# A change to a kernel

A Trainium2 kernel in Tile for eight cores. Each change is traced through the code before it is run; then its result is given, and at the end why.

## The inputs

From the reference program:

~~~python
D_MODEL = 1024
BATCH = 1
SEQ = 2048
DEPTH = 2
DEC_BATCH = 1
DEC_SEQ = 256
PAST_LEN = 128
N_MIXERS = 2
N_ATTN_LAYERS = (DEPTH + 1) // 2
N_FNET_LAYERS = DEPTH // 2
DA_HEADS = 8
DA_HEAD_DIM = D_MODEL // DA_HEADS // 2
DA_V_DIM = 2 * DA_HEAD_DIM
FN_GROUPS = 8
FN_GROUP_DIM = D_MODEL // FN_GROUPS
Q_BLOCK = 128
EPS = 1e-6
SUBLN_EPS = 1e-5
LAMBDA_STD = 0.1
kernel_name = "diffattn_fnet_interleaved_encoder"
_drawn_inputs = setup_float32
def setup_float32(seed: int = 0) -> dict:
    key = jax.random.key(0)
    ks = jax.random.split(key, 16)
    D = D_MODEL
    na, nf = N_ATTN_LAYERS, N_FNET_LAYERS
    nrm = jax.random.normal
    return {
        "x_prompt": nrm(ks[0], (BATCH, SEQ, D), jnp.float32),
        "x_sample": nrm(ks[1], (DEC_BATCH, DEC_SEQ, D), jnp.float32),
        "attn_norm": 1.0 + 0.01 * nrm(ks[2], (na, D), jnp.float32),
        "attn_w_in": nrm(ks[3], (na, D, 4 * D), jnp.float32) * D ** -0.5,
        "attn_lambda_q1": LAMBDA_STD * nrm(ks[4], (na, DA_HEAD_DIM), jnp.float32),
        "attn_lambda_k1": LAMBDA_STD * nrm(ks[5], (na, DA_HEAD_DIM), jnp.float32),
        "attn_lambda_q2": LAMBDA_STD * nrm(ks[6], (na, DA_HEAD_DIM), jnp.float32),
        "attn_lambda_k2": LAMBDA_STD * nrm(ks[7], (na, DA_HEAD_DIM), jnp.float32),
        "attn_subln": 1.0 + 0.01 * nrm(ks[8], (na, DA_V_DIM), jnp.float32),
        "attn_w_out": nrm(ks[9], (na, D, D), jnp.float32) * D ** -0.5,
        "fnet_norm": 1.0 + 0.01 * nrm(ks[10], (nf, D), jnp.float32),
        "fnet_w_in": nrm(ks[11], (nf, D, 2 * D), jnp.float32) * D ** -0.5,
        "fnet_w_out": nrm(ks[12], (nf, D, D), jnp.float32) * D ** -0.5,
        "final_norm": 1.0 + 0.01 * nrm(ks[13], (D,), jnp.float32),
    }
def setup_float32(seed=0):
    import zlib
    import numpy as np
    out = dict(_drawn_inputs(seed))
    spreads = {}
    factors = {'attn_norm': 5.878,
     'attn_lambda_k1': 3.78,
     'attn_lambda_q2': 3.988,
     'attn_subln': 8.0,
     'fnet_norm': 8.0,
     'final_norm': 5.483}
    for name, (base, spread) in spreads.items():
        noise = np.random.default_rng([zlib.crc32(name.encode()), seed]).standard_normal(out[name].shape)
        drawn = base * np.exp(spread * noise) if base else spread * noise
        out[name] = __import__('jax').numpy.asarray(drawn.astype(out[name].dtype))
    for name, factor in factors.items():
        out[name] = (out[name] * factor).astype(out[name].dtype)
    return out
def setup_inputs():
    return {k: jnp.asarray(v).astype(jnp.bfloat16) for k, v in setup_float32(0).items()}
~~~

## The kernel

This version passes the check below.

~~~python
import numpy as np
import concourse.bass as bass
from concourse import mybir
from concourse.libnrt import PhysicalAddress
from concourse.replica_groups import logical_to_physical_core_id, get_dma_mask_from_physical
F32, F16, BF = mybir.dt.float32, mybir.dt.float16, mybir.dt.bfloat16
ALU = mybir.AluOpType
AF = mybir.ActivationFunctionType
GROUPS = [list(range(8))]
S = 2048
SS = 256
T = S + SS
D = 1024
KT = 8
OWN = 288
def input_shard_spec():
    return {}
def _tables():
    k2 = np.arange(128)
    ang = 2 * np.pi * np.outer(k2, k2) / 128
    cs = np.concatenate([np.cos(ang), np.sin(ang)], 1) / 16.0
    csn = np.stack([cs, -cs], 1)
    s = np.arange(1024)
    m = np.arange(512)
    ae = 2 * np.pi * (np.outer(s, 2 * m) % 2048) / 2048
    ao = 2 * np.pi * (np.outer(s, 2 * m + 1) % 2048) / 2048
    df = np.stack([np.cos(ae), np.sin(ae), np.cos(ao), np.sin(ao)], 1) / 64.0
    df = df.reshape(8, 128, 4, 512).transpose(1, 0, 2, 3)
    ny = ((-1.0) ** np.arange(128) / 64.0).reshape(128, 1)
    s2 = np.arange(256)
    a2 = 2 * np.pi * (np.outer(s2, s2) % 256) / 256
    sc = 8.0 / np.sqrt(256.0 * 128.0)
    ds = np.stack([np.cos(a2), -np.sin(a2)], 1) * sc
    ds = ds.reshape(2, 128, 2, 256).transpose(1, 0, 2, 3)
    slopes = np.repeat((8.0 * 2.0 ** -(np.arange(8) + 1.0))[:, None], 128, 1)[:, :, None]
    f16 = lambda a: np.ascontiguousarray(a).astype(np.float16)
    return dict(csn=f16(csn), df=f16(df), ny=f16(ny), ds=f16(ds),
                slopes=np.ascontiguousarray(slopes).astype(np.float32),
                idh=np.eye(128, dtype=np.float16),
                m32=np.ascontiguousarray((np.arange(128)[:, None] % 32 == np.arange(128)[None, :] % 32) / 1024.0).astype(np.float32))
def kernel(tc, ins, outs):
    nc = tc.nc
    ENG = mybir.EngineType
    with tc.manual_schedule(engines={ENG.PE, ENG.DVE, ENG.Activation, ENG.SP, ENG.Pool}):
        _body(tc, ins, outs)
def _body(tc, ins, outs):
    nc = tc.nc
    from contextlib import ExitStack
    ENG = mybir.EngineType
    tb = {k: nc.inline_tensor(v, name="tab_" + k) for k, v in _tables().items()}
    PSUM = bass.MemoryType.PSUM
    xp, xs = ins["x_prompt"], ins["x_sample"]
    w_in = ins["attn_w_in"]
    pid_a = nc.scalar.partition_id()
    pid_g = nc.gpsimd.partition_id()
    def after(dma, inst, reason):
        tc.add_manual_dep(dma.ins, inst.ins.name, mybir.DependencyInfo(mybir.DependencyClass.Sync, mybir.DependencyReason.DATA), reason=reason)
    def opened(outs_, sems):
        x = tc.collective(replica_groups=GROUPS, shared_outs=outs_, sems=sems)
        return x, x.__enter__()
    def a2a(cc, k, dst, src):
        inc = cc.remote_dma_broadcast_einops(dst[:], src[:], remote_sem=cc.sems[k], rearrange="R P S F -> S P R F")
        cc.wait_inc(cc.sems[k], inc, acquire=[dst[:]])
    with ExitStack() as es, nc.allow_non_contiguous_dma(reason="small loads"):
        per = es.enter_context(tc.sbuf_pool(name="per", bufs=1))
        att = es.enter_context(tc.sbuf_pool(name="att", bufs=1))
        ones_bf = per.tile([128, 128], BF, name="ones_bf")
        nc.vector.memset(ones_bf[:], 1.0)
        ones_f = per.tile([128, 128], F32, name="ones_f")
        nc.vector.memset(ones_f[:], 1.0)
        nhalf = per.tile([128, 18], F32, name="nhalf")
        nc.vector.memset(nhalf[:], -0.5)
        epsx = per.tile([128, 1], F32, name="epsx")
        nc.vector.memset(epsx[:], 1e-6)
        idh = per.tile([128, 128], F16, name="idh")
        idb = per.tile([128, 128], BF, name="idb")
        qT = att.tile([128, T], F16, name="qT")
        kT = att.tile([128, T], F16, name="kT")
        V = att.tile([128, 18, 129], F16, name="V")
        zg = att.tile([128, 18, 128], F16, name="zg")
        bias = att.tile([128, 3968], F16, name="bias")
        xown = per.tile([128, KT, OWN], BF, name="xown")
        slope = per.tile([128, 1], F32, name="slope")
        neglam = per.tile([128, 1], F32, name="neglam")
        gsub = per.tile([128, 1], F32, name="gsub")
        gf = per.tile([128, KT], F32, name="gf")
        gab = per.tile([128, KT], BF, name="gab")
        gfb = per.tile([128, KT], BF, name="gfb")
        gsb = per.tile([128, 1], BF, name="gsb")
        lamv = per.tile([128, 4, 64], BF, name="lamv")
        rc = per.tile([128, 18], F32, name="rc")
        rch = per.tile([128, 18], F32, name="rch")
        rsS = per.tile([128, SS], F32, name="rsS")
        send1 = per.tile([128, 8, OWN], F16, name="send1")
        xw = es.enter_context(tc.sbuf_pool(name="xw", bufs=1))
        xT = xw.tile([128, KT, T], BF, name="xT")
        wg = xw.tile([128, KT, 4, 128], F16, name="wg")
        late = es.enter_context(tc.sbuf_pool(name="late", bufs=1, reuse_waits="tile"))
        wo = late.tile([128, KT, D], BF, name="wo")
        wo_src = ins["attn_w_out"][0].rearrange("(t p) c -> p t c", p=128)
        wi_src = ins["fnet_w_in"][0].rearrange("(t p) c -> p t c", p=128)
        with tc.tile_pool(name="aps", bufs=1, space=PSUM) as ap, tc.sbuf_pool(name="atw", bufs=1, reuse_waits="tile") as aw:
            big = lambda: ap.tile([128, 1024], F32, name="sp", bufs=3)
            bank = lambda shape=(128, 512), dt=F32: ap.tile(list(shape), dt, name="ob", bufs=2)
            rs = aw.tile([128, S], F32, name="rs")
            def load_w(eng, pid, j):
                wb = aw.tile([128, KT, 128], BF, name="wb%d" % j, tag="ost", bufs=2)
                eng.dma_start(out=wb[:], in_=w_in[0, :, bass.ds(pid * 128 + j * 1024, 128)].rearrange("(t p) c -> p t c", p=128))
                return wb
            wbs = {}
            nc.gpsimd.dma_start(out=slope[:], in_=tb["slopes"][bass.ds(pid_g, 1), :, :].rearrange("a p o -> (a p) o"))
            nc.scalar.dma_start(out=gab[:], in_=ins["attn_norm"][0].rearrange("(t p) -> p t", p=128))
            for j in (1, 0):
                wbs[j] = load_w(nc.scalar, pid_a, j)
            nc.scalar.preload_act_table_set("natural_log_exp_and_others")
            for o, n in ((0, 256), (256, 256), (512, 512), (1024, 512), (1536, 512)):
                nc.sync.dma_start(out=xT[:, :, o:o + n], in_=xp[0, o:o + n, :], transpose=True)
            pid_s = nc.sync.partition_id()
            wbs[2] = load_w(nc.sync, pid_s, 2)
            nc.sync.dma_start(out=xT[:, :, 2048:2304], in_=xs[0], transpose=True)
            wbs[3] = load_w(nc.sync, pid_s, 3)
            for i, nm in enumerate(("attn_lambda_q1", "attn_lambda_k1", "attn_lambda_q2", "attn_lambda_k2")):
                nc.sync.dma_start(out=lamv[:, i, :], in_=ins[nm][0:1, :].to_broadcast([128, 64]))
            nc.sync.dma_start(out=gsb[:], in_=ins["attn_subln"].rearrange("o p -> p o"))
            nc.sync.dma_start(out=idh[:], in_=tb["idh"][:])
            nc.sync.dma_start(out=gfb[:], in_=ins["fnet_norm"][0].rearrange("(t p) -> p t", p=128))
            bm = aw.tile([128, 2, 128], F16, name="bm", tag="y", bufs=2)
            nc.gpsimd.iota(bm[:, 0], pattern=[[-1, 128]], base=0, channel_multiplier=1, allow_small_or_imprecise_dtypes=True)
            nc.gpsimd.iota(bm[:, 1], pattern=[[1, 128]], base=0, channel_multiplier=-1, allow_small_or_imprecise_dtypes=True)
            nc.gpsimd.iota(bias[:, 0:1920], pattern=[[-1, 1920]], base=1920, channel_multiplier=1, allow_small_or_imprecise_dtypes=True)
            nc.gpsimd.iota(bias[:, 2048:3968], pattern=[[1, 1920]], base=128, channel_multiplier=-1, allow_small_or_imprecise_dtypes=True)
            nc.vector.tensor_tensor(bias[:, 1920:2048], bm[:, 0], bm[:, 1], op=ALU.max)
            nc.gpsimd.memset(V[:, :, 128:129], 1.0)
            warm = aw.tile([128, 512], BF, name="warm", tag="sqj", bufs=2)
            nc.vector.memset(warm[:], 0.0)
            wp = bank()
            for i in range(9):
                nc.tensor.matmul(wp[:], ones_bf[:], warm[:], start=True, stop=True)
            kq0, k2, k3 = big(), big(), big()
            kp = [kq0[:, 0:512], None, k2[:, 0:512], k3[:, 0:512]]
            qp0 = kq0[:, 512:1024]
            sqs = {}
            sss = {}
            def proj(out, j, o, n, ts=range(KT)):
                for t in ts:
                    nc.tensor.matmul(out, wg[:, t, j, :], xT[:, t, o:o + n], start=t == 0, stop=t == KT - 1)
            def fold_w(eng, j):
                eng.tensor_mul(wg[:, :, j, :], wbs[j][:], gab[:].unsqueeze(2).to_broadcast([128, KT, 128]))
            def squares(ci, o, n, tags=("pt", "pt")):
                if n == 512:
                    lo, hi = [aw.tile([128, 4, 512], BF, name="sq%d" % i, tag=tags[i], bufs=7 if tags[i] == "pt" else 3) for i in range(2)]
                else:
                    sq = aw.tile([128, KT, n], BF, name="sqS", tag="p", bufs=3)
                    lo, hi = sq[:, 0:4, :], sq[:, 4:8, :]
                nc.vector.tensor_mul(lo[:, 0:4, :], xT[:, 0:4, o:o + n], xT[:, 0:4, o:o + n])
                nc.scalar.activation(hi[:, 0:3, :], xT[:, 4:7, o:o + n], AF.Square)
                nc.gpsimd.tensor_mul(hi[:, 3, :], xT[:, 7, o:o + n], xT[:, 7, o:o + n])
                nc.vector.tensor_add(lo[:, 0:4, :], lo[:, 0:4, :], hi[:, 0:4, :])
                sqs[ci] = lo
            def rsqrt(out, ps):
                nc.scalar.activation(out, ps, AF.Ln, scale=1.0 / D, bias=epsx[:, 0:1])
                nc.scalar.activation(out, out, AF.Exp, scale=-0.5)
            def rstd(ci, n, out):
                ss = bank()
                for t in range(4):
                    nc.tensor.matmul(ss[:, :n], ones_bf[:], sqs[ci][:, t, :], start=t == 0, stop=t == 3)
                return lambda: rsqrt(out, ss[:, :n])
            def columns(b0, nb):
                sc = bank((128, 16))
                for b in range(nb):
                    ci, o = (b0 + b) // 4, 128 * ((b0 + b) % 4)
                    for t in range(4):
                        nc.tensor.matmul(sc[:, b:b + 1], sqs[ci][:, t, o:o + 128], ones_bf[:, 0:1], start=t == 0, stop=t == 3)
                def act():
                    rsqrt(rc[:, b0:b0 + nb], sc[:, :nb])
                    nc.gpsimd.tensor_scalar(rch[:, b0:b0 + nb], rc[:, b0:b0 + nb], scalar1=0.5, scalar2=None, op0=ALU.mult)
                return act
            def k_out(ci, ps, n=512, r=None):
                o = 512 * ci
                nc.vector.tensor_mul(kT[:, o:o + n], ps, rs[:, o:o + n] if r is None else r)
            def q_out(ci, ps, n=512, r=None):
                o = 512 * ci
                nc.vector.scalar_tensor_tensor(qT[:, o:o + n], ps, -1.0, rs[:, o:o + n] if r is None else r, op0=ALU.mult, op1=ALU.mult)
            rsl = lambda ci: rs[:, 512 * ci:512 * ci + 512]
            fold_w(nc.vector, 1)
            nc.vector.tensor_scalar(bias[:], bias[:], scalar1=slope[:, 0:1], scalar2=None, op0=ALU.mult)
            fold_w(nc.gpsimd, 0)
            for h in (0, 256):
                proj(kq0[:, h:h + 256], 1, h, 256)
                proj(kq0[:, 512 + h:768 + h], 0, h, 256)
            squares(0, 0, 512)
            act = rstd(0, 512, rsl(0))
            squares(1, 512, 512)
            act()
            kp[1] = bank()[:]
            proj(kp[1], 1, 512, 512)
            act = rstd(1, 512, rsl(1))
            k_out(0, kp[0])
            q_out(0, qp0)
            act()
            k_out(1, kp[1])
            squares(2, 1024, 512)
            proj(kp[2], 1, 1024, 512)
            qp1 = bank()[:]
            proj(qp1, 0, 512, 512)
            q_out(1, qp1)
            act = rstd(2, 512, rsl(2))
            squares(3, 1536, 512, ("pt", "p"))
            act()
            proj(kp[3], 1, 1536, 512)
            col = columns(0, 8)
            act3 = rstd(3, 512, rsl(3))
            col()
            fold_w(nc.vector, 2)
            k_out(2, kp[2])
            def scores(t, c):
                sps = [big(), big()]
                for h in (0, 512):
                    for m in range(2):
                        k0 = c * 1024 + h
                        nc.tensor.matmul(sps[m][:, h:h + 512], qT[64 * m:64 * m + 64, t * 128:t * 128 + 128],
                                         kT[64 * m:64 * m + 64, k0:k0 + 512], start=True, stop=True)
                return sps
            PT, OS, SB, MX, ost = {}, {}, {}, {}, {}
            groups = [[0, 1, 2, 3], [4, 5, 6, 7], [8, 9, 10], [16, 17], [11, 12, 13], [14], [15]]
            group_of = {t: g for g in groups for t in g}
            TAIL = (11, 14, 15)
            def ttr(t, c, m, sp):
                if t not in SB:
                    SB[t] = [aw.tile([128, 2048], F32, name="sb", bufs=4) for _ in range(2)]
                    MX[t] = aw.tile([128, 2, 2], F32, name="mx", bufs=4)
                mx = MX[t]
                bo = 1920 - 128 * t + c * 1024
                nc.vector.tensor_tensor_reduce(
                    out=SB[t][m][:, c * 1024:c * 1024 + 1024], in0=sp[:], in1=bias[:, bo:bo + 1024], scale=0.125,
                    scalar=3e38 if c == 0 else mx[:, m, 0:1], op0=ALU.add, op1=ALU.min, accum_out=mx[:, m, c:c + 1])
            def softmax(t, m, split=1):
                p = aw.tile([128, 2048], F16, name="p", bufs=3)
                pt = aw.tile([128, 16, 128], F16, name="pt", bufs=7)
                n = 2048 // split
                for i in range(split):
                    nc.scalar.activation(p[:, n * i:n * i + n], SB[t][m][:, n * i:n * i + n], AF.Exp, scale=-1.0, bias=MX[t][:, m, 1:2])
                    nc.sync.dma_start_transpose(out=pt[:, 16 // split * i:16 // split * (i + 1), :], in_=p[:, n * i:n * i + n])
                PT[t, m] = pt
            events = {}
            def later(n, f):
                events.setdefault(half[0] + n, []).append(f)
            half = [0]
            pend = []
            def evac(f):
                if False:
                    pend.append(f)
                else:
                    f()
            def vz_units(kind, blks):
                hold = {}
                nb, b0 = len(blks), blks[0]
                j = 2 if kind == "v" else 3
                def unit(i):
                    if i == 0:
                        hold["ps"] = bank((128, 2, 128))
                    b = blks[i]
                    for t in range(KT):
                        nc.tensor.matmul(hold["ps"][:, i, :], xT[:, t, b * 128:b * 128 + 128], wg[:, t, j, :], start=t == 0, stop=t == KT - 1)
                    if i == nb - 1:
                        evac(drain)
                def drain():
                    ps = hold["ps"]
                    if kind == "v":
                        nc.vector.tensor_mul(V[:, b0:b0 + nb, 0:128], ps[:, :nb], rc[:, b0:b0 + nb].unsqueeze(2).to_broadcast([128, nb, 128]))
                        return
                    raw = aw.tile([128, 2, 128], F32, name="raw", bufs=4)
                    nc.scalar.copy(raw[:, :nb], ps[:, :nb])
                    sc = rc[:, b0:b0 + nb].unsqueeze(2).to_broadcast([128, nb, 128])
                    th = aw.tile([128, 2, 128], F16, name="th", bufs=3)
                    for k in range(nb):
                        nc.scalar.activation(th[:, k], ps[:, k], AF.Tanh, scale=rch[:, b0 + k:b0 + k + 1])
                    def rest():
                        nc.gpsimd.tensor_mul(raw[:, :nb], raw[:, :nb], sc)
                        nc.gpsimd.tensor_mul(th[:, :nb], th[:, :nb], raw[:, :nb])
                        nc.gpsimd.tensor_add(zg[:, b0:b0 + nb], th[:, :nb], raw[:, :nb])
                    later(1, rest)
                return lambda: [unit(i) for i in range(nb)]
            def q_units(ci):
                def unit(h):
                    ps = bank((128, 256))
                    o = 512 * ci + 256 * h
                    proj(ps[:], 0, o, 256)
                    evac(lambda: nc.vector.scalar_tensor_tensor(qT[:, o:o + 256], ps[:], -1.0, rs[:, o:o + 256], op0=ALU.mult, op1=ALU.mult))
                return [lambda: unit(0), lambda: unit(1)]
            def sample_kq_units():
                def u2():
                    ps = bank((128, 256))
                    proj(ps[:], 1, 2048, 256)
                    evac(lambda: k_out(4, ps[:], 256, rsS[:]))
                def u3():
                    ps = bank((128, 256))
                    proj(ps[:], 0, 2048, 256)
                    evac(lambda: q_out(4, ps[:], 256, rsS[:]))
                return [u2, u3]
            def pv_units(t):
                def mk(m, k0):
                    def f():
                        if m == 0 and k0 == 0:
                            OS[t] = bank((128, 2, 129))
                        for kb in range(k0, k0 + 8):
                            nc.tensor.matmul(OS[t][:, m, :], PT[t, m][:, kb, :], V[:, kb, :], start=kb == 0, stop=kb == 15)
                        if m == 1 and k0 == 8:
                            pv_done(t)
                    return f
                return [mk(m, k0) for m in range(2) for k0 in (0, 8)]
            def pv_done(t):
                g = group_of[t]
                if t in (14, 15):
                    group_done(g, OS[t][:].unsqueeze(1))
                    return
                def drain():
                    if t == g[0]:
                        ost[g[0]] = aw.tile([128, 4, 2, 129], F32, name="ost", bufs=2)
                    nc.scalar.copy(ost[g[0]][:, t - g[0]], OS[t][:])
                    if t == g[-1]:
                        group_done(g, ost[g[0]])
                evac(drain)
            def group_done(g, O):
                n = len(g)
                hold = {}
                zb = zg[:, g[0]:g[0] + n]
                def c1():
                    r = aw.tile([128, 4, 2], F32, name="r", bufs=2)
                    nc.vector.reciprocal(r[:, :n], O[:, :n, :, 128])
                    nc.vector.tensor_scalar(r[:, :n, 1], r[:, :n, 1], scalar1=neglam[:, 0:1], scalar2=None, op0=ALU.mult)
                    dd = aw.tile([128, 4, 128], F32, name="dd", bufs=2)
                    if g[0] in TAIL:
                        for i in range(n):
                            nc.vector.tensor_scalar(dd[:, i], O[:, i, 0, 0:128], scalar1=r[:, i, 0:1], scalar2=None, op0=ALU.mult)
                        for i in range(n):
                            nc.vector.scalar_tensor_tensor(dd[:, i], O[:, i, 1, 0:128], r[:, i, 1:2], dd[:, i], op0=ALU.mult, op1=ALU.add)
                    else:
                        pr = aw.tile([128, 4, 2, 128], F32, name="pr", bufs=1)
                        nc.gpsimd.tensor_mul(pr[:, :n], O[:, :n, :, 0:128], r[:, :n].unsqueeze(3).to_broadcast([128, n, 2, 128]))
                        nc.gpsimd.tensor_add(dd[:, :n], pr[:, :n, 0], pr[:, :n, 1])
                        nc.gpsimd.tensor_mul(pr[:, :n, 0], dd[:, :n], dd[:, :n])
                        hold["pr"] = pr
                    hold["dd"] = dd
                def c2():
                    dd = hold["dd"]
                    st = aw.tile([128, 4], F32, name="st", bufs=2)
                    rr = aw.tile([128, 4], F32, name="rr", bufs=2)
                    y = aw.tile([128, 4, 128], F16, name="y", bufs=2)
                    hold["y"] = y
                    if g[0] in TAIL:
                        sqj = aw.tile([128, 128], F32, name="sqj", bufs=2)
                        for i in range(n):
                            nc.vector.tensor_tensor_reduce(out=sqj[:], in0=dd[:, i], in1=dd[:, i], scale=1.0 / 128, scalar=1e-5,
                                                           op0=ALU.mult, op1=ALU.add, accum_out=st[:, i:i + 1])
                    else:
                        nc.vector.tensor_reduce(st[:, :n], hold["pr"][:, :n, 0], axis=mybir.AxisListType.X, op=ALU.add)
                        nc.vector.tensor_scalar(st[:, :n], st[:, :n], scalar1=1.0 / 128, scalar2=1e-5, op0=ALU.mult, op1=ALU.add)
                    nc.gpsimd.tensor_tensor(rr[:, :n], st[:, :n], nhalf[:, :n], op=ALU.pow)
                    if g[0] in TAIL:
                        for i in range(n):
                            nc.vector.scalar_tensor_tensor(y[:, i], dd[:, i], rr[:, i:i + 1], zb[:, i], op0=ALU.mult, op1=ALU.mult)
                    else:
                        nc.gpsimd.tensor_mul(dd[:, :n], dd[:, :n], rr[:, :n].unsqueeze(2).to_broadcast([128, n, 128]))
                        nc.gpsimd.tensor_mul(y[:, :n], dd[:, :n], zb)
                def c3():
                    yp = bank((128, 4, 128), F16)
                    for i in range(n):
                        nc.tensor.transpose(yp[:, i], hold["y"][:, i], idh[:])
                    def drain():
                        if g[0] >= 16:
                            nc.scalar.activation(send1[:, :, 256:288], yp[:, 0:2].rearrange("p a (b c) -> p (a b) c", c=32), AF.Copy, scale=gsub[:, 0:1])
                        else:
                            half_, r0 = (0, g[0]) if g[0] < 8 else (128, g[0] - 8)
                            nc.scalar.activation(send1[:, r0:r0 + n, half_:half_ + 128], yp[:, :n], AF.Copy, scale=gsub[:, 0:1])
                    evac(drain)
                if g[0] in TAIL:
                    later(1, lambda: (c1(), c2()))
                    later(2, c3)
                else:
                    later(1, c1)
                    later(4, c2)
                    later(8, c3)
            def sample_scores():
                SB[16] = aw.tile([128, 2, 2, 256], F32, name="sbS", tag="sb", bufs=4)
                MX[16] = aw.tile([128, 2, 2], F32, name="mx", bufs=4)
                for t in (16, 17):
                    sp = big()
                    for m in range(2):
                        nc.tensor.matmul(sp[:, 512 * m:512 * m + 256], qT[64 * m:64 * m + 64, t * 128:t * 128 + 128],
                                         kT[64 * m:64 * m + 64, 2048:2304], start=True, stop=True)
                    for m in range(2):
                        bo = 1920 - 128 * (t - 16)
                        nc.vector.tensor_tensor_reduce(
                            out=SB[16][:, t - 16, m], in0=sp[:, 512 * m:512 * m + 256], in1=bias[:, bo:bo + 256], scale=0.125,
                            scalar=3e38, op0=ALU.add, op1=ALU.min, accum_out=MX[16][:, t - 16, m:m + 1])
            def sample_softmax():
                p = aw.tile([128, 2, 2, 256], F16, name="pS", tag="p", bufs=3)
                pt = aw.tile([128, 8, 128], F16, name="ptS", tag="pt", bufs=7)
                for t in range(2):
                    for m in range(2):
                        nc.scalar.activation(p[:, t, m], SB[16][:, t, m], AF.Exp, scale=-1.0, bias=MX[16][:, t, m:m + 1])
                nc.sync.dma_start_transpose(out=pt[:], in_=p[:].rearrange("p a b c -> p (a b c)"))
                PT[16] = pt
            def sample_pv_units():
                def mk(t):
                    def f():
                        OS[t] = bank((128, 2, 129))
                        for m in range(2):
                            for kb in range(2):
                                nc.tensor.matmul(OS[t][:, m, :], PT[16][:, 4 * (t - 16) + 2 * m + kb, :], V[:, 16 + kb, :], start=kb == 0, stop=kb == 1)
                        pv_done(t)
                    return f
                return [mk(16), mk(17)]
            vu = [vz_units("v", [b, b + 1]) for b in range(0, 18, 2)]
            zu = [vz_units("z", [b, b + 1]) for b in range(0, 18, 2)]
            others = vu + q_units(2) + zu[0:2] + sample_kq_units() + zu[2:4] + q_units(3) + zu[4:6] + zu[8:9] + zu[6:8]
            pvq = []
            def run(q, k):
                for _ in range(min(k, len(q))):
                    q.pop(0)()
            def lambdas():
                lj = aw.tile([128, 64], F32, name="lj", tag="sqj", bufs=2)
                ls = aw.tile([128, 2], F32, name="ls")
                for i in range(2):
                    nc.vector.tensor_tensor_reduce(out=lj[:], in0=lamv[:, 2 * i, :], in1=lamv[:, 2 * i + 1, :], scale=1.0, scalar=0.0,
                                                   op0=ALU.mult, op1=ALU.add, accum_out=ls[:, i:i + 1])
                nc.scalar.activation(ls[:], ls[:], AF.Exp)
                def neg():
                    nc.vector.tensor_tensor(neglam[:], ls[:, 1:2], ls[:, 0:1], op=ALU.subtract)
                    nc.vector.tensor_scalar(neglam[:], neglam[:], scalar1=-0.2, scalar2=None, op0=ALU.add)
                return neg
            def pair(t, c):
                sps = scores(t, c)
                return lambda: [ttr(t, c, m, sps[m]) for m in range(2)]
            tt = pair(0, 0)
            act3()
            tt()
            k_out(3, kp[3])
            columns(8, 8)()
            squares(4, 2048, 256)
            run(others, 1)
            pair(1, 0)()
            run(others, 1)
            rstd(4, 256, rsS[:])()
            columns(16, 2)()
            neg = lambdas()
            nc.scalar.preload_act_table_set("exp_and_others")
            fold_w(nc.gpsimd, 3)
            nc.gpsimd.tensor_copy(idb[:], idh[:])
            nc.gpsimd.tensor_copy(gf[:], gfb[:])
            nc.gpsimd.tensor_scalar(gsub[:], gsb[:], scalar1=0.4, scalar2=None, op0=ALU.mult)
            half[0] = 2
            order = [(0, 0), (1, 0), (0, 1), (1, 1)] + [(t, s) for t in range(2, 16) for s in range(2)]
            wsteps = [(wo, wo_src, i, slice(0, D)) for i in range(KT)]
            for t in range(1, 16):
                for s in range(2):
                    h = half[0]
                    tt = pair(*order[h])
                    for f in events.pop(h, ()):
                        f()
                    tt()
                    if t > 0:
                        softmax(t - 1, s)
                    late_, pend[:] = pend[:], []
                    for f in late_:
                        f()
                    if h == 21:
                        sample_softmax()
                    if h == 3:
                        neg()
                    if h == 19:
                        sample_scores()
                    if h == 16:
                        nc.gpsimd.tensor_copy(xown[:, :, 0:128], xT[:, :, bass.ds(pid_g * 128, 128)])
                        nc.gpsimd.tensor_copy(xown[:, :, 128:256], xT[:, :, bass.ds(pid_g * 128 + 1024, 128)])
                        nc.gpsimd.tensor_copy(xown[:, :, 256:288], xT[:, :, bass.ds(pid_g * 32 + 2048, 32)])
                    if s and t >= 2 and wsteps:
                        tl, src, i, cols = wsteps.pop(0)
                        nc.sync.dma_start(out=tl[:, i, cols], in_=src[:, i, cols])
                    if h == 29:
                        assert not others
                        wi = xw.tile([128, KT, 2 * D], BF, name="wi", tag="xT")
                    if h in (29, 30):
                        i = 2 * (h - 29)
                        nc.sync.dma_start(out=wi[:, i:i + 2, 0:D], in_=wi_src[:, i:i + 2, 0:D])
                    if t >= 3 and s == 0:
                        run(pv_units(t - 3), 4)
                    else:
                        run(others, {2: 2, 3: 2, 4: 2, 5: 3}.get(h, 2 if t in (5, 8) else 1))
                    if h == 23:
                        run(sample_pv_units(), 2)
                    half[0] += 1
            for f in pend:
                f()
            half[0] = 32
            softmax(15, 0, 2)
            softmax(15, 1, 2)
            for i in (4, 6):
                nc.sync.dma_start(out=wi[:, i:i + 2, 0:D], in_=wi_src[:, i:i + 2, 0:D])
            for t, ms in ((13, (0, 1)), (14, (0, 1)), (15, (0, 1))):
                for m in ms:
                    for f in events.pop(half[0], ()):
                        f()
                    run(pv_units(t)[2 * m:2 * m + 2], 2)
                    half[0] += 1
            recv1 = att.tile([128, 8, OWN], F16, name="recv1", tag="V")
            x1, c1 = opened([recv1[:]], 1)
            while events:
                for f in events.pop(half[0], ()):
                    f()
                half[0] += 1
            a2a(c1, 0, recv1, send1)
            x1.__exit__(None, None, None)
        _post(tc, ins, outs, es, locals())
def _post(tc, ins, outs, es, env):
    nc = tc.nc
    ENG = mybir.EngineType
    PSUM = bass.MemoryType.PSUM
    names = ("tb", "att", "xw", "late", "wo", "wi", "wi_src", "recv1", "xown", "gf", "ones_bf", "epsx", "nhalf", "idb", "after", "opened", "a2a")
    (tb, att, xw, late, wo, wi, wi_src, recv1, xown, gf, ones_bf, epsx, nhalf, idb, after, opened, a2a) = [env[k] for k in names]
    post = es.enter_context(tc.sbuf_pool(name="post", bufs=1, reuse_waits="tile"))
    dft = post.tile([128, 8, 4, 512], F16, name="dft")
    wf = post.tile([128, KT, D], BF, name="wf")
    csn = post.tile([128, 2, 256], F16, name="csn")
    ny = post.tile([128, 1], F16, name="ny")
    dsm = post.tile([128, 2, 2, 256], F16, name="dsm")
    m32 = post.tile([128, 128], F32, name="m32")
    x2 = post.tile([128, KT, OWN], F32, name="x2")
    x2p = post.tile([128, KT, OWN], BF, name="x2p")
    xg = xw.tile([128, KT, OWN], BF, name="xg", tag="wg")
    send2 = att.tile([128, 8, OWN], F16, name="send2", tag="qT")
    recv2 = att.tile([128, 8, OWN], F16, name="recv2", tag="kT")
    sz = att.tile([128, 8, OWN], F16, name="sz", tag="zg")
    pp = es.enter_context(tc.tile_pool(name="pps", bufs=1, space=PSUM))
    b1 = lambda shape=(128, 512): pp.tile(list(shape), F32, name="b1", bufs=4)
    b2 = lambda: pp.tile([128, 512], F32, name="b2", bufs=4)
    def parity(dst, src):
        return (dst[:, 0:256].rearrange("p (two h i) -> p two h i", two=2, h=2),
                src[:, 0:256].rearrange("p (h i two) -> p two h i", h=2, two=2))
    x2c, c2 = opened([recv2[:]], 1)
    ss = b2()
    for c in range(KT):
        ps = b1()
        for h in range(KT):
            mm = nc.tensor.matmul(ps[:, :OWN], wo[:, h, c * 128:(c + 1) * 128], recv1[:, h, :], start=h == 0, stop=h == KT - 1)
        if c == 0:
            for tl, nm in ((csn, "csn"), (ny, "ny"), (dsm, "ds"), (m32, "m32")):
                after(nc.sync.dma_start(out=tl[:], in_=tb[nm][:]), mm, "after the first exchange")
            nc.sync.dma_start(out=dft[:, :, 0, :], in_=tb["df"][:, :, 0, :])
            nc.sync.dma_start(out=dft[:, :, 1, :], in_=tb["df"][:, :, 1, :])
            for t in range(0, KT, 4):
                nc.sync.dma_start(out=wi[:, t:t + 4, D:2 * D], in_=wi_src[:, t:t + 4, D:2 * D])
            nc.sync.dma_start(out=dft[:, :, 2, :], in_=tb["df"][:, :, 2, :])
            nc.sync.dma_start(out=dft[:, :, 3, :], in_=tb["df"][:, :, 3, :])
        nc.vector.tensor_add(x2[:, c, :], ps[:, :OWN], xown[:, c, :])
        nc.scalar.activation(xg[:, c, :], x2[:, c, :], AF.Copy, scale=gf[:, c:c + 1])
        sq = post.tile([128, OWN], BF, name="sq2", bufs=3)
        nc.scalar.activation(sq[:], x2[:, c, :], AF.Square)
        if c >= 1:
            nc.tensor.matmul(ss[:, :OWN], ones_bf[:], sqp[:], start=c == 1, stop=False)
        sqp = sq
        o, i = parity(x2p[:, c], x2[:, c])
        for two in range(2):
            nc.gpsimd.tensor_copy(o[:, two], i[:, two])
        nc.gpsimd.tensor_copy(x2p[:, c, 256:288], x2[:, c, 256:288])
    lnp = post.tile([128, OWN], F32, name="lnp")
    r2 = post.tile([128, OWN], F32, name="r2")
    nc.scalar.preload_act_table_set("natural_log_exp_and_others")
    def proj(c):
        ps = b1()
        for t in range(KT):
            mm = nc.tensor.matmul(ps[:, :OWN], wi[:, t, c * 128:(c + 1) * 128], xg[:, t, :], start=t == 0, stop=t == KT - 1)
        return ps, mm
    ups = []
    for g in range(8):
        ups.append(proj(g)[0])
        if g == 0:
            nc.tensor.matmul(ss[:, :OWN], ones_bf[:], sqp[:], start=False, stop=True)
            nc.scalar.activation(lnp[:], ss[:, :OWN], AF.Ln, scale=1.0 / D, bias=epsx[:, 0:1])
            nc.scalar.activation(r2[:], lnp[:], AF.Exp, scale=-0.5)
            nc.scalar.preload_act_table_set("exp_and_others")
        nc.vector.tensor_mul(send2[:, g, :], ups[g][:, :OWN], r2[:])
    a2a(c2, 0, recv2, send2)
    x2c.__exit__(None, None, None)
    def zproj(g):
        ps, mm = proj(8 + g)
        zn = post.tile([128, OWN], F16, name="zn", bufs=3)
        nc.vector.tensor_mul(zn[:], ps[:, :OWN], r2[:])
        th = post.tile([128, OWN], F16, name="th", bufs=3)
        nc.scalar.activation(th[:], zn[:], AF.Tanh, scale=0.5)
        o, i = parity(sz[:, g], th)
        _, j = parity(sz[:, g], zn)
        nc.vector.scalar_tensor_tensor(o, i, 1.0, j, op0=ALU.add, op1=ALU.mult)
        nc.vector.scalar_tensor_tensor(sz[:, g, 256:288], th[:, 256:288], 1.0, zn[:, 256:288], op0=ALU.add, op1=ALU.mult)
    for g in range(3):
        zproj(g)
    s3e = post.tile([128, 8, 160], BF, name="s3e")
    s3o = post.tile([128, 8, 128], BF, name="s3o")
    r3e = post.tile([128, 8, 160], BF, name="r3e")
    r3o = post.tile([128, 8, 128], BF, name="r3o")
    XA = post.tile([128, 2, 8, 256], F16, name="XA")
    XS = post.tile([128, 2, 256], F16, name="XS")
    us = post.tile([128, 256], F16, name="us")
    q = post.tile([128, 2, 512], F32, name="q")
    x3c, c3 = opened([r3e[:], r3o[:]], 2)
    nc.gpsimd.tensor_copy(us[:].rearrange("p (r i) -> p r i", r=8), recv2[:, :, 256:288])
    def group_dft(f):
        for R in range(0, 8, 2):
            xa = b1((128, 2, 256))
            for i in range(2):
                mm = nc.tensor.matmul(xa[:, i, :], recv2[:, R + i, 0:128], csn[:, 0, :], start=True, stop=False, skip_group_check=True)
                nc.tensor.matmul(xa[:, i, :], recv2[:, R + i, 128:256], csn[:, f, :], start=False, stop=True, skip_group_check=True)
            if R % 4:
                nc.scalar.copy(XA[:, f, R:R + 2], xa[:])
            else:
                nc.vector.tensor_copy(XA[:, f, R:R + 2], xa[:])
        return mm
    def seq_dft(par, misc):
        Q = b1()
        P = b1()
        for R in range(8):
            nc.tensor.matmul(Q[:], XA[:, par, R, 128:256], dft[:, R, 2 * par + 1, :], start=R == 0, stop=R == 7)
        nc.scalar.copy(q[:, par, :], Q[:])
        for R in range(8):
            nc.tensor.matmul(P[:], XA[:, par, R, 0:128], dft[:, R, 2 * par, :], start=R == 0, stop=R == 7)
        dst = (s3e, s3o)[par]
        qv = q[:, par, :]
        v = lambda a: a.rearrange("p (r i) -> p r i", i=64)
        nc.vector.tensor_sub(dst[:, :, 0:64], v(P[:]), v(qv))
        if par == 0:
            nc.vector.tensor_copy(dst[:, 0, 64:65], misc[:, 256:257])
            nc.vector.tensor_add(dst[:, 0, 65:128], P[:, 511:448:-1], qv[:, 511:448:-1])
            nc.vector.tensor_add(dst[:, 1:8, 64:128], v(P[:, 448:0:-1]), v(qv[:, 448:0:-1]))
        else:
            nc.vector.tensor_add(dst[:, :, 64:128], v(P[:, 511::-1]), v(qv[:, 511::-1]))
    mm = group_dft(0)
    for h in range(2):
        dd = nc.sync.dma_start(out=wf[:, 4 * h:4 * h + 4, :], in_=ins["fnet_w_out"][0].rearrange("(t p) c -> p t c", p=128)[:, 4 * h:4 * h + 4, :])
        after(dd, mm, "after the second exchange")
    xa = b1((128, 2, 256))
    for f in range(2):
        nc.tensor.matmul(xa[:, f, :], us[:, 128 * f:128 * f + 128], csn[:, 0, :], start=True, stop=True, skip_group_check=True)
    nc.scalar.copy(XS[:], xa[:])
    zproj(3)
    misc = b1()
    n = 0
    for t in range(2):
        for j in range(2):
            nc.tensor.matmul(misc[:, 0:256], XS[:, t, 128 * j:128 * j + 128], dsm[:, t, j, :], start=n == 0, stop=n == 3)
            n += 1
    for R in range(8):
        nc.tensor.matmul(misc[:, 256:257], XA[:, 0, R, 0:128], ny[:], start=R == 0, stop=R == 7, skip_group_check=True)
    nc.scalar.copy(s3e[:, :, 128:160], misc[:, 0:256].rearrange("p (r i) -> p r i", r=8))
    seq_dft(0, misc)
    a2a(c3, 0, r3e, s3e)
    for g in range(4, 8):
        zproj(g)
    group_dft(1)
    seq_dft(1, None)
    a2a(c3, 1, r3o, s3o)
    x3c.__exit__(None, None, None)
    gz = att.tile([128, 8, OWN], BF, name="gz", tag="qT")
    Y = att.tile([128, 2, D], BF, name="Y", tag="bias")
    YS = post.tile([128, 256], BF, name="YS")
    wbuf = late.tile([128, 8, D], BF, name="wbuf", tag="wo")
    xbuf = xw.tile([128, 8, D], BF, name="xbuf", tag="xT")
    GS = post.tile([128, 8, 256], BF, name="GS")
    fins = []
    fg = post.tile([128, D], BF, name="fg")
    nc.sync.dma_start(out=fg[:], in_=ins["final_norm"][None, :].to_broadcast([128, D]))
    fgS = post.tile([128, 256], BF, name="fgS")
    for j in range(4):
        nc.sync.dma_start(out=fgS[32 * j:32 * j + 32, :], in_=ins["final_norm"][None, 256 * j:256 * j + 256].to_broadcast([32, 256]))
    def residual(i):
        pair = [b2(), b2()]
        for c in range(KT):
            nc.tensor.matmul(pair[c // 4][:, c % 4 * 128:c % 4 * 128 + 128], x2p[:, c, 128 * i:128 * i + 128], idb[:], start=c % 4 == 0, stop=False, skip_group_check=True)
        fins.append(pair)
    def gate(lo, n, r3, c0):
        for h in range(2):
            nc.vector.tensor_mul(gz[:, 4 * h:4 * h + 4, lo:lo + n], r3[:, 4 * h:4 * h + 4, c0:c0 + n], sz[:, 4 * h:4 * h + 4, lo:lo + n])
    sts = [post.tile([128, 3], F32, name="fst%d" % i) for i in range(3)]
    def final_mm(i):
        ps = fins[i]
        for h in range(2):
            for g in range(8):
                nc.tensor.matmul(ps[h][:], gz[:, g, 128 * i:128 * i + 128], wf[:, g, h * 512:h * 512 + 512],
                                 start=False, stop=g == 7, skip_group_check=True)
            junk = post.tile([128, 512], BF, name="junk", bufs=2)
            nc.scalar.activation(junk[:], ps[h][:], AF.Square, accum_out=sts[i][:, h:h + 1])
    def final_norm(i):
        ps, st = fins[i], sts[i]
        nc.vector.tensor_add(st[:, 0:1], st[:, 0:1], st[:, 1:2])
        nc.vector.tensor_scalar(st[:, 0:1], st[:, 0:1], scalar1=1.0 / D, scalar2=1e-6, op0=ALU.mult, op1=ALU.add)
        nc.gpsimd.tensor_tensor(st[:, 2:3], st[:, 0:1], nhalf[:, 0:1], op=ALU.pow)
        for h in range(2):
            nc.vector.scalar_tensor_tensor(Y[:, i, 512 * h:512 * h + 512], ps[h][:], st[:, 2:3], fg[:, 512 * h:512 * h + 512], op0=ALU.mult, op1=ALU.mult)
    pS = [None]
    def sample_mm():
        ps = b1()
        pS[0] = ps
        for j in range(4):
            for c in range(2):
                nc.tensor.matmul(ps[32 * j:32 * j + 32, 128 * c:128 * c + 128], x2p[:, 2 * j + c, 256:288], idb[:], start=c == 0, stop=False,
                                 skip_group_check=True, tile_position=(0, 32 * j))
        for g in range(8):
            for j in range(4):
                nc.tensor.matmul(ps[32 * j:32 * j + 32, 0:256], gz[:, g, 256:288], wf[:, g, 256 * j:256 * j + 256], start=False, stop=g == 7,
                                 skip_group_check=True, tile_position=(0, 32 * j))
        junk = post.tile([128, 512], BF, name="junk", bufs=2)
        nc.scalar.activation(junk[:, 0:256], ps[:, 0:256], AF.Square, accum_out=sts[2][:, 0:1])
    def sample_norm():
        ps, st = pS[0], sts[2]
        nc.tensor.matmul(ps[:, 384:385], m32[:], st[:, 0:1], start=True, stop=True, skip_group_check=True)
        nc.vector.tensor_scalar(st[:, 1:2], ps[:, 384:385], scalar1=1e-6, scalar2=None, op0=ALU.add)
        nc.gpsimd.tensor_tensor(st[:, 2:3], st[:, 1:2], nhalf[:, 0:1], op=ALU.pow)
        nc.vector.scalar_tensor_tensor(YS[:], ps[:, 0:256], st[:, 2:3], fgS[:], op0=ALU.mult, op1=ALU.mult)
    parts = [(Y[:, 0, :], wbuf), (YS[:], GS), (Y[:, 1, :], xbuf)]
    whole = [wbuf, GS, xbuf]
    x4c, c4 = opened([w[:] for w in whole], 6)
    def send(k):
        src, G = parts[k]
        for arm in tc.SwitchCoreId([ENG.Pool], n=128):
            rank = arm.logical % 8
            node = int(arm) // 128
            phys = lambda r: logical_to_physical_core_id(arm.logical - rank + r, node)
            if rank != 0:
                dst = phys(0)
                pa = PhysicalAddress.from_phys(dst, node_id=node)
                c4.remote_dma(G[:, rank, :], src, remote_sem=c4.sems[2 * k + rank // 4], pid=pa.pnc, routing_id=pa.rid,
                              dma_engine_mask=get_dma_mask_from_physical(arm.pa.phys, dst))
            else:
                if k == 0:
                    c4.wait_entry_barrier(synchronizes=[w[:] for w in whole])
                for i, rs_ in enumerate((range(1, 4), range(4, 8))):
                    c4.wait_inc(c4.sems[2 * k + i], sum(bin(get_dma_mask_from_physical(phys(r), arm.pa.phys)).count("1") for r in rs_), acquire=[G[:, rs_[0]:rs_[-1] + 1, :]])
    residual(0)
    residual(1)
    gate(0, 128, r3e, 0)
    gate(256, 32, r3e, 128)
    final_mm(0)
    sample_mm()
    gate(128, 128, r3o, 0)
    final_norm(0)
    send(0)
    sample_norm()
    send(1)
    final_mm(1)
    final_norm(1)
    send(2)
    x4c.__exit__(None, None, None)
    op = outs[0][0].rearrange("(h r i two) d -> two h i r d", h=2, r=8, two=2)
    osm = outs[1][0].rearrange("(r t) (j c) -> j t r c", r=8, j=4)
    with tc.If(nc.sync.partition_id() == 0):
        for k in range(3):
            src, G = parts[k]
            for r0, r1 in ((0, 1), (1, 4), (4, 8)):
                if k == 1:
                    for j in range(4):
                        v = slice(32 * j, 32 * j + 32)
                        nc.sync.dma_start(out=osm[j, :, r0:r1, :], in_=G[v, r0:r1, :] if r0 else YS[v].unsqueeze(1))
                else:
                    for h in range(2):
                        v = slice(64 * h, 64 * h + 64)
                        nc.sync.dma_start(out=op[k // 2, h, :, r0:r1, :], in_=G[v, r0:r1, :] if r0 else Y[v, k // 2, :].unsqueeze(1))
~~~

## The check

Each version is built for the chip and then run in the instruction-level simulator with its race detector on. The run must end, and the outputs must be finite and agree with the reference within bounds. A version can fail by a data race, a semaphore race, a deadlock, NaN or inf, wrong values, a read of memory that it has not written, or a refusal by the build. The simulator fills memory that was never written with NaN and refuses most reads of bytes that still belong to an earlier tile. Tile gives a tile its slot at its first write; tiles of one tag take their slots in the order in which the code first writes them, while other ready work may be reordered; a deadlock over slots is found when the kernel is built. The race detector takes semaphore waits and drains, with what follows from them, as order. Queue order serves between TensorE's matmuls and transposes, except in the row-tile case below; on another engine it does not order a compute instruction's write after an earlier compute instruction's read, whatever the distance. It also counts as data races, when nothing orders them, two engines on one PSUM bank and 32-partition quadrant, reads included; two matmuls from different row tiles of one tiling mode into one bank and quadrant; and two Pool instructions in which different Q7 cores both read or both write the same 16 partitions, the cores being counted from each operand's start partition. A wait on an engine's compute instruction covers its earlier compute instructions. Most reads of SBUF or PSUM bytes last written under another tensor's name are refused, padding included.

## Change 1, to the kernel above

~~~diff
--- before.py
+++ after.py
@@ -222,9 +222,10 @@
                                          kT[64 * m:64 * m + 64, k0:k0 + 512], start=True, stop=True)
                 return sps
             PT, OS, SB, MX, ost = {}, {}, {}, {}, {}
-            groups = [[0, 1, 2, 3], [4, 5, 6, 7], [8, 9, 10], [16, 17], [11, 12, 13], [14], [15]]
+            groups = [[0, 1, 2, 3], [4, 5, 6, 7], [8, 9, 10], [16, 17], [11, 12], [13], [14], [15]]
             group_of = {t: g for g in groups for t in g}
-            TAIL = (11, 14, 15)
+            TAIL = (13, 14, 15)
+            tail = {}
             def ttr(t, c, m, sp):
                 if t not in SB:
                     SB[t] = [aw.tile([128, 2048], F32, name="sb", bufs=4) for _ in range(2)]
@@ -242,6 +243,22 @@
                     nc.scalar.activation(p[:, n * i:n * i + n], SB[t][m][:, n * i:n * i + n], AF.Exp, scale=-1.0, bias=MX[t][:, m, 1:2])
                     nc.sync.dma_start_transpose(out=pt[:, 16 // split * i:16 // split * (i + 1), :], in_=p[:, n * i:n * i + n])
                 PT[t, m] = pt
+            def exps(t, m, pieces):
+                p = aw.tile([128, 2048], F16, name="p", bufs=3)
+                n = 2048 // pieces
+                for i in range(pieces):
+                    nc.scalar.activation(p[:, n * i:n * i + n], SB[t][m][:, n * i:n * i + n], AF.Exp, scale=-1.0, bias=MX[t][:, m, 1:2])
+                pt = aw.tile([128, 16, 128], F16, name="pt", bufs=7)
+                PT[t, m] = pt
+                tp = []
+                def turn(i):
+                    if not tp:
+                        tp.append(ap.tile([128, 16, 128], F16, name="sp", bufs=3))
+                    b = slice(16 // pieces * i, 16 // pieces * (i + 1))
+                    for kb in range(b.start, b.stop):
+                        nc.tensor.transpose(tp[0][:, kb, :], p[:, 128 * kb:128 * kb + 128], idh[:])
+                    nc.vector.tensor_copy(pt[:, b, :], tp[0][:, b, :])
+                return turn
             events = {}
             def later(n, f):
                 events.setdefault(half[0] + n, []).append(f)
@@ -311,7 +328,7 @@
                 return [mk(m, k0) for m in range(2) for k0 in (0, 8)]
             def pv_done(t):
                 g = group_of[t]
-                if t in (14, 15):
+                if t in TAIL:
                     group_done(g, OS[t][:].unsqueeze(1))
                     return
                 def drain():
@@ -375,8 +392,7 @@
                             nc.scalar.activation(send1[:, r0:r0 + n, half_:half_ + 128], yp[:, :n], AF.Copy, scale=gsub[:, 0:1])
                     evac(drain)
                 if g[0] in TAIL:
-                    later(1, lambda: (c1(), c2()))
-                    later(2, c3)
+                    tail[g[0]] = (lambda: (c1(), c2()), c3)
                 else:
                     later(1, c1)
                     later(4, c2)
@@ -460,7 +476,9 @@
                     for f in events.pop(h, ()):
                         f()
                     tt()
-                    if t > 0:
+                    if h == 31:
+                        turn14 = exps(14, 1, 2)
+                    else:
                         softmax(t - 1, s)
                     late_, pend[:] = pend[:], []
                     for f in late_:
@@ -481,9 +499,6 @@
                     if h == 29:
                         assert not others
                         wi = xw.tile([128, KT, 2 * D], BF, name="wi", tag="xT")
-                    if h in (29, 30):
-                        i = 2 * (h - 29)
-                        nc.sync.dma_start(out=wi[:, i:i + 2, 0:D], in_=wi_src[:, i:i + 2, 0:D])
                     if t >= 3 and s == 0:
                         run(pv_units(t - 3), 4)
                     else:
@@ -494,22 +509,42 @@
             for f in pend:
                 f()
             half[0] = 32
-            softmax(15, 0, 2)
-            softmax(15, 1, 2)
-            for i in (4, 6):
+            turn0 = exps(15, 0, 2)
+            turn1 = exps(15, 1, 4)
+            for i in (0, 2, 4, 6):
                 nc.sync.dma_start(out=wi[:, i:i + 2, 0:D], in_=wi_src[:, i:i + 2, 0:D])
-            for t, ms in ((13, (0, 1)), (14, (0, 1)), (15, (0, 1))):
-                for m in ms:
+            def step(n=1):
+                for _ in range(n):
                     for f in events.pop(half[0], ()):
                         f()
-                    run(pv_units(t)[2 * m:2 * m + 2], 2)
                     half[0] += 1
+            run(pv_units(13), 4)
+            step()
+            turn14(0)
+            turn14(1)
+            tail[13][0]()
+            u14, u15 = pv_units(14), pv_units(15)
+            run(u14, 2)
+            step()
+            turn0(0)
+            turn0(1)
+            run(u14, 2)
+            run(u15, 2)
+            for i in range(4):
+                turn1(i)
+                if i == 1:
+                    run(u15, 1)
+                    step(2)
+            tail[14][0]()
+            tail[13][1]()
+            run(u15, 1)
+            tail[15][0]()
+            while events:
+                step()
+            tail[14][1]()
             recv1 = att.tile([128, 8, OWN], F16, name="recv1", tag="V")
             x1, c1 = opened([recv1[:]], 1)
-            while events:
-                for f in events.pop(half[0], ()):
-                    f()
-                half[0] += 1
+            tail[15][1]()
             a2a(c1, 0, recv1, send1)
             x1.__exit__(None, None, None)
         _post(tc, ins, outs, es, locals())
~~~

### Trace

1. The diff, hunk by hunk.
 - `groups`/`TAIL`: tile 13 becomes its own group; [11, 12] leaves the tail path; dict `tail` is new.
 - `exps`: writes a `p` slot (tag p, 3), takes one `sp` PSUM tile (tag sp, 3) and one `pt` (tag pt, 7); PE transposes plus DVE copies replace the DMA transpose.
 - `pv_done`: tile 13 is read straight from its `ob` bank, as 14 and 15 were.
 - `group_done`: tail stages go into `tail` instead of `later`.
 - Loop: at h == 31 `exps(14, 1, 2)`; the `wi` loads at 29 and 30 move after the loop.
 - End: a hand-ordered sequence of `step`, turns, PV units and tail stages.

2. Operands of `exps`. `tp` is [128,16,128] F16 = 4096 B per partition, equal to `big()`'s 1024 F32, so two banks. `p` and `idh` are F16 and the output is F16, as a transpose requires. Block kb lands at byte 256·kb: kb 0–7 in the first bank, 8–15 in the second, and none straddles. `tp[k, kb, q]` has the layout the DMA transpose gave `pt`. `idh` is loaded early. Legal.

3. Does `turn1` (4 pieces) let PE write blocks 4–7 while DVE reads 0–3 of the same bank? It is one tile, and the tracked same-bank pairs of two engines within a tensor are serialized, so the overlap costs time only.

4. Slots of p, pt, sp. `p`: (13,1), (14,0), (14,1), (15,0), (15,1); the last two reuse slots whose readers are the earlier DMA transposes. `pt` with 7: (14,1) follows (11,0), (15,0) follows (11,1), (15,1) follows (12,0); PV of 11 ran at h=28 and of 12 at h=30. `sp`: turn14, turn0 and turn1 follow the three last score tiles, read by `ttr` already issued. No problem in these tags.

5. Inputs of the exps: SB[14][1] and MX[14][:,1,1:2] come from c=1, `order` index 4+2·12+1 = 29, before h=31. Tile 15 finishes at index 31. Written in time.

6. Event times. h = 2+2(t-1)+s, and PV of t-3 runs at s == 0. PV(10) falls at t=13, h=26. Group 8 is not tail, so c1 is at 27, c2 at 30, and c3 at 34. PV at h=23 puts group 16's c1 at 24, c2 at 27, c3 at 31. PV(12) is at h=30: group 11 has c1 at 31, c2 at 34, c3 at 38.

7. The end sequence with its half values: PV(13), `step()` does 32 (empty); turn14; c1/c2 of 13; half of PV(14); `step()` does 33 (empty); turn0; rest of PV(14); half of PV(15); turn1(0), turn1(1); `run(u15, 1)`; `step(2)` does 34 and 35. So 34 fires c3 of group 8 (appended at 26) and then c2 of group 11 (appended at 30). After that come turn1(2), turn1(3) and `tail[14][0]()`.

8. Tag `ob`, 2 slots, in write order: OS12 (h=30), yp16 (h=31), OS13, OS14, OS15, yp8. OS13 replaces OS12, released by the scalar copy. OS14 replaces yp16. OS15 replaces OS13, released by c1 of 13, issued earlier. Then yp8: both slots hold OS14 and OS15. OS14 is read only by c1 of 14, inside `tail[14][0]()`; OS15 only by c1 of 15, later still. Can c1 of 14 run before yp8?

9. In written order, no. On PE, yp8's transposes stand before those of turn1(2) and turn1(3). On DVE, `nc.vector.tensor_copy(pt[:, b, :], ...)` of turn1(2) and (3) stand before c1 of 14 and need those transposes. So yp8 waits for c1(14), which waits behind copies of transposes queued behind yp8. That is a cycle.

10. Does it depend on PE or DVE keeping the written order, which `manual_schedule` appears to ask for? Suppose the turns slip ahead. Tag `dd`, 2 slots, order dd8, dd11, dd13, dd14: dd14 takes dd11's slot or dd13's. dd13 is read up to c2 of 13, and its product into y13 takes the slot of y16, read by c3 at 31; so dd13 can be released early, though dd11 is the older. c2 of 11 writes y11; tag `y` (2) then holds y8 and y13, y8 waiting for c3 of 8 (yp8), y13 for c3 of 13. So dd11 is stuck until yp8 as well; with slots handed out in rotation that gives a second cycle yp8 → OS14 → dd14 → dd11 → y11 → y8 → yp8. If dd13's slot serves instead, only step 9's cycle remains.

11. Was this closed before? In the former loop, 34's events ran ahead of the first PV(14) unit, so yp8 took a slot with only PV(13)'s bank live. The new sequence places both OS14 and OS15 before event 34.

12. Remaining places. `wi` loads after the loop still precede `_post`; the tile's first write follows the last reads of xT, with `others` empty at 29. Group 13's c3 sends to rows 5, columns 128–255; group 11 to rows 3–4: the shares cover send1 once. pr (1 slot): pr8's last reader is at 30, pr11 starts at 31.

13. Weighing: values, layouts and banks hold. The slot order of tag `ob` at event 34 makes PE wait for a DVE release that stands behind PE's own later transposes, on every schedule that keeps engine order. The forecast is a deadlock over slots, found at the build.

Verdict before the run: it deadlocks (chance of passing: 4 in 100).

### Result

The version deadlocked.

~~~text
concourse.bass_interp.DeadlockException: Deadlock detected!
Tile ob_2050 (needed by I-2051, InstMatmult from kernel.py::386) is waiting for a slot of tag 'ob' (without tag= or offset=, a tile's tag is its name) of pool 'aps' (bufs=2); all of that tag's slots are held by ob_1962, ob_2014.
Tile y_2057 (needed by I-2062, InstTensorTensor from kernel.py::382) is waiting for a slot of tag 'y' (without tag= or offset=, a tile's tag is its name) of pool 'atw' (bufs=2); all of that tag's slots are held by y_1810, y_1957.
If the tiles on a line above must be live at the same time, raise bufs= for their tag or give some of them another tag.
Core 0, ins I-2052, InstMatmult from kernel.py::386 deadlocked waiting for instruction I-2051, InstMatmult from kernel.py::386 to start in instruction I-2052
Core 0, ins I-2053, InstMatmult from kernel.py::386 deadlocked waiting for instruction I-2052, InstMatmult from kernel.py::386 to start in instruction I-2053
Core 0, ins I-2054, InstActivation from kernel.py::392 deadlocked waiting for instruction I-2051, InstMatmult from kernel.py::386 to complete in instruction I-2054
Core 0, ins I-2054, InstActivation from kernel.py::392 deadlocked waiting for instruction I-2053, InstMatmult from kernel.py::386 to complete in instruction I-2054
Core 0, ins I-2063, InstMatmult from kernel.py::259 deadlocked waiting for instruction I-2053, InstMatmult from kernel.py::386 to start in instruction I-2063
Core 0, ins I-2064, InstMatmult from kernel.py::259 deadlocked waiting for instruction I-2063, InstMatmult from kernel.py::259 to start in instruction I-2064
Core 0, ins I-2065, InstMatmult from kernel.py::259 deadlocked waiting for instruction I-2063, InstMatmult from kernel.py::259 to start in instruction I-2065
Core 0, ins I-2065, InstMatmult from kernel.py::259 deadlocked waiting for instruction I-2064, InstMatmult fro
~~~

## Trying a fix

Steps 8 and 9 found it: `ob_2050` is group 8's `yp`, held off by `ob_1962` (OS14) and `ob_2014` (OS15); I-2063, a transpose of `turn1(2)`, queues behind it. `y_2057` is step 10's y11. Event 34 must precede OS14, and the tail stages must release slots in order.

~~~diff
--- before.py
+++ after.py
@@ -393,5 +393,5 @@
                     evac(drain)
                 if g[0] in TAIL:
-                    tail[g[0]] = (lambda: (c1(), c2()), c3)
+                    tail[g[0]] = (c1, c2, c3)
                 else:
                     later(1, c1)
@@ -524,4 +524,6 @@
             turn14(1)
             tail[13][0]()
+            tail[13][1]()
+            step(2)
             u14, u15 = pv_units(14), pv_units(15)
             run(u14, 2)
@@ -537,13 +539,15 @@
                     step(2)
             tail[14][0]()
-            tail[13][1]()
+            tail[13][2]()
+            tail[14][1]()
             run(u15, 1)
             tail[15][0]()
             while events:
                 step()
-            tail[14][1]()
+            tail[15][1]()
+            tail[14][2]()
             recv1 = att.tile([128, 8, OWN], F16, name="recv1", tag="V")
             x1, c1 = opened([recv1[:]], 1)
-            tail[15][1]()
+            tail[15][2]()
             a2a(c1, 0, recv1, send1)
             x1.__exit__(None, None, None)
~~~

Tag `ob` now runs OS13, yp8, OS14, OS15, yp13, yp11, yp14, yp15, and tag `y` y13, y11, y14, y15. With two slots in rotation, the last reader of each predecessor is written before the tile that takes its slot; `dd` follows the same rule. Event 38 still fires in the closing loop. No tile grows. What remains is a fault in the new PSUM transposes or the moved loads, hidden so far by the deadlock. Chance of passing: 86 in 100.

The patched version passed the check.

The run confirms that the order as patched builds and passes; the patched version was not run on a chip. It cures the fault. What it gives up is placing group 8's c3 and group 11's c2 behind PV(14), `turn0`, three of the four PV(15) units and the first two pieces of `turn1`. "Event 34 must precede OS14" is too strong: by the code, a slot outside tag `ob` for that `yp` would also break the wait. It would have to come from tag `sp`, because three two-bank `sp` slots and two `ob` slots fill the eight PSUM banks. The split of `(c1(), c2())` and the reordered last stages were not tested alone.

## Why change 1 failed

The rule, from the message, is that a tile's first write waits for a slot of its tag while PE, whose written order `manual_schedule` keeps here, starts its instructions in order. When all slots of the tag are held, at least one slot's releasing read must therefore not depend on work queued behind the write that waits.

In the passing kernel the same `bank` line ran at half 34 before the first PV(14) unit, so neither OS14 nor OS15 was yet placed.

On a chip. The build stops while the instructions are being ordered, so no program exists and nothing reaches a chip.

The trace in hindsight. The forecast was right, by the right cause. Steps 8 and 9 decided it.

The message settles, for PE, the question of engine order that opens step 10. It also bears out the part of step 10 where y11 finds y8 and y13 in both `y` slots. The rest of step 10, a second cycle through dd14 and dd11, rested on a guess about slot rotation, and the printed message names no `dd` tile. The patched version runs c2 of group 11 before c1 of 14, so dd11 is read before dd14 is written and that cycle cannot form; its pass does not show whether it would have.

To carry over. When a kernel's tail is reordered by hand under `manual_schedule`, list the first writes of each slot tag in the new order and check that, where all the tag's slots are held, at least one held tile's releasing read neither waits for the blocked write itself, directly or through other tiles, nor stands, on its engine, behind work that does.
